# A change to a kernel

A Trainium2 kernel in raw Bass. Each change is traced through the code before it is run; then its result is given, and at the end why.

## The inputs

From the reference program:

~~~python
D_MODEL = 1024
BATCH = 1
SEQ = 2048
DEPTH = 1
HEAD_DIM = 64
ATTN_GROUPS = ((128, 1), (512, 4), (2048, 16))
N_ATTN_GROUPS = len(ATTN_GROUPS)
HEADS_PER_GROUP = 8
N_ATTN_HEADS = N_ATTN_GROUPS * HEADS_PER_GROUP
ATTN_OUT_WIDTH = HEADS_PER_GROUP * HEAD_DIM
QKV_WIDTH = 3 * N_ATTN_HEADS * HEAD_DIM
BLOCK = 128
REL_BUCKETS = 32
REL_MAX_DIST = 2048
SSM_WIDTH = D_MODEL // 2
SSM_GROUP = 16
SSM_GROUPS = SSM_WIDTH // SSM_GROUP
SSM_STATE = 64
IN_WIDTH = QKV_WIDTH + SSM_WIDTH + 2 * D_MODEL
N_EXPERTS = 32
TOP_K = 4
D_FF = D_MODEL
SWIGLU_LIMIT = 7.0
SWIGLU_ALPHA = 1.702
EPS = 1e-6
kernel_name = "hybrid_dilated_attn_s5_moe_block"
~~~

The reference program's inputs, by name, type and shape:

~~~text
x: float32 [1, 2048, 1024]
g_mix: float32 [1, 1024]
w_in: float32 [1, 1024, 7168]
q_gain: float32 [1, 3, 64]
k_gain: float32 [1, 3, 64]
rel_bias: float32 [32, 24]
ssm_a_re: float32 [1, 32, 64]
ssm_a_im: float32 [1, 32, 64]
ssm_log_dt: float32 [1, 32]
ssm_b_re: float32 [1, 32, 64, 16]
ssm_b_im: float32 [1, 32, 64, 16]
ssm_c_re: float32 [1, 32, 16, 64]
ssm_c_im: float32 [1, 32, 16, 64]
ssm_d: float32 [1, 512]
w_glu: float32 [1, 512, 512]
b_glu: float32 [1, 512]
w_attn_proj: float32 [1, 512, 1024]
w_ssm_proj: float32 [1, 512, 1024]
w_out: float32 [1, 1024, 1024]
g_ffn: float32 [1, 1024]
w_router: float32 [1, 1024, 32]
b_router: float32 [1, 32]
w_gate_up: float32 [1, 32, 1024, 2048]
b_gate_up: float32 [1, 32, 2048]
w_down: float32 [1, 32, 1024, 1024]
b_down: float32 [1, 32, 1024]
~~~

## The kernel

This version passes the check below. Parts that the changes do not touch are left out, as marked.

~~~python
import math
from contextlib import ExitStack
import numpy as np
import concourse.bass as bass
from concourse import mybir
ALU = mybir.AluOpType
ACT = mybir.ActivationFunctionType
AX = mybir.AxisListType
F32 = mybir.dt.float32
F32R = mybir.dt.float32r
I32 = mybir.dt.int32
U32 = mybir.dt.uint32
ds = bass.ds
P = 128
D = 1024
KD = D // P
S = 2048
NT = S // P
DH = 64
GROUPS = ((128, 1), (512, 4), (2048, 16))
HG = 8
AW = HG * DH
NFT = AW // P
QKV = 3 * len(GROUPS) * AW
EPS = 1e-6
CH = 512
# ... lines 27 to 30 left out
STEPS_W = 384
RW = DH + 2
SW = 512
SG, SC, SN = 32, 16, 64
# ... lines 35 to 52 left out
class Tools:
# ... lines 54 to 57 left out
    def sb(self, name, shape, dt=F32):
        return self.ctx.enter_context(self.nc.sbuf_tensor(f"{self.tag}_{name}", list(shape), dt))
    def ps(self, name, shape=(P, 512), dt=F32):
        return self.ctx.enter_context(self.nc.psum_tensor(f"{self.tag}_{name}", list(shape), dt))
# ... lines 62 to 72 left out
    def sems(self, names):
        return [self.sem(n) for n in names.split()]
# ... lines 75 to 86 left out
def make_constants(nc, ident, upper, ones):
    with ExitStack() as ctx:
        t_ = Tools(nc, ctx, "cst")
        filled, made = t_.sems("filled made")
# ... lines 91 to 102 left out
def project(nc, x, g_row, w_in, ident, ssm, rel_bias, onehot, prm, rho, s5_d, rows_d, rep_d, u_d, qkv_d, gate_d,
# ... lines 104 to 125 left out
    with ExitStack() as ctx:
        t_ = Tools(nc, ctx, "prj")
# ... lines 128 to 145 left out
        (g_in, ss_ready, ms_ready, rms_ready, rstd_ready, h_ready, turned, hh_ready, hl_ready, wh_ready, wl_ready,
         w_free, mm, o_ready, summed, sq_ready, hss_ready, hms_ready, hrms_ready, hrstd_ready) = t_.sems(
# ... lines 148 to 150 left out
        zeroed, pads_out = t_.sems("zeroed pads_out")
        (prm_in, dt_ready, step, decay_known, rho_ready, tab_ready, hot_in, negated, rows_mm, rows_saved,
         rows_out, rep_out) = t_.sems("prm_in dt_ready step decay_known rho_ready tab_ready hot_in negated rows_mm rows_saved "
                             "rows_out rep_out")
        cpad_out = [t_.sem(f"cpad_out{z}") for z in range(2)]
        (c_in, step_p, blocks_ready, cpad_ready, inm_ready, in_turned, first_mm, inT_saved, first_saved, inT_out,
         first_out, step_f) = t_.sems("c_in step_p blocks_ready cpad_ready inm_ready in_turned first_mm inT_saved first_saved inT_out "
# ... lines 158 to 172 left out
        rows = [t[0:HG, at:at + STEPS_W] for t, at in ((xt[2], 0), (xt[2], 512), (gb, 0))]
# ... lines 174 to 188 left out
        before = [sum(k == Q for k in kinds[:n]) for n in range(len(kinds) + 1)]
# ... lines 190 to 194 left out
        with nc.Block() as block:
# ... lines 196 to 235 left out
            def _(sp):
# ... lines 237 to 284 left out
                def store_rows():
                    sp.wait_ge(rows_saved, NG)
                    for g in range(NG):
                        sp.dma_start(rows_d[g * HG:(g + 1) * HG, :], rows[g]).then_inc(rows_out, 16)
# ... lines 289 to 416 left out
            def _(act):
# ... lines 418 to 430 left out
                def high(b):
                    for h in range(2):
                        act.wait_ge(turned, 2 * b + h + 1)
                        act.activation(hh[:, 4 * h:4 * h + 4, b * P:(b + 1) * P],
                                       pt[h][:, :].rearrange("p (k n) -> p k n", k=4), ACT.Copy).then_inc(hh_ready, 1)
                def split(s):
# ... lines 437 to 444 left out
                    act.activation(wh[:, s % RING, :], buf[:, :], ACT.Copy).then_inc(wh_ready, 1)
                def leave(n):
# ... lines 447 to 455 left out
                    else:
# ... lines 457 to 462 left out
                        act.activation(ot[n % OR][:, :], po[n % OB][:, :],
                                       ACT.Sigmoid if kind == GATE else ACT.Copy).then_inc(o_ready, 1)
# ... lines 465 to 474 left out
                for m in range(NM):
                    for t in range(NT):
# ... lines 477 to 488 left out
                        if (m, t) == (MAPS, 9):
                            act.wait_ge(decay_known, 1)
                            act.activation(rho[:, :], lre, ACT.Exp, scale=float(TS)).then_inc(rho_ready, 1)
                leave(NM * NT - 1)
            @block.vector
            def _(dve):
# ... lines 495 to 512 left out
                def low(b):
                    for h in range(2):
                        part = (slice(None), slice(4 * h, 4 * h + 4), slice(b * P, (b + 1) * P))
                        dve.wait_ge(hh_ready, 2 * b + h + 1)
                        tt(hl[part], pt[h][:, :].rearrange("p (k n) -> p k n", k=4), hh[part].bitcast(F32),
                           ALU.subtract).then_inc(hl_ready, 1)
                def split(s):
                    dve.wait_ge(wh_ready, s + 1)
                    tt(wl[:, s % RING, :], landed(s)[0][:, :], wh[:, s % RING, :].bitcast(F32), ALU.subtract).then_inc(
                        wl_ready, 1)
                def leave(n):
# ... lines 524 to 531 left out
                    tsc(hms[:, z, :], hss[:, z, :], 1.0 / DH, EPS, ALU.mult, ALU.add).then_inc(hms_ready, 1)
# ... lines 533 to 539 left out
                    tt(ot[n % OR][:, :].rearrange("p (h d) -> p h d", h=HG),
                       po[n % OB][:, :].rearrange("p (h d) -> p h d", h=HG),
                       hrstd[:, z, :].unsqueeze(2).to_broadcast([P, HG, DH]), ALU.mult).then_inc(o_ready, 1)
                go = Steps(dve, step)
                def cmul(re, im, ar, ai, b_r, b_i, t):
# ... lines 545 to 548 left out
                    tt(re, t[0], t[1], ALU.subtract)
                    go(tt(im, t[2], t[3], ALU.add))
                def square(re, im, a, b, t):
# ... lines 552 to 554 left out
                    tt(re, t[0], t[1], ALU.subtract)
                    go(tsc(im, t[2], 2.0, None, ALU.mult))
                def maps():
                    t4 = vv[8:12]
                    one, two = slice(0, PAIRS), slice(PAIRS, 2 * PAIRS)
# ... lines 560 to 581 left out
                    for _ in range(HALVINGS):
# ... lines 583 to 585 left out
                        tt(vv[4], t4[0], t4[1], ALU.subtract)
# ... lines 587 to 598 left out
                    for dst, (f0, b0), (f1, b1), op in ((br, (fr, br0), (fi, bi0), ALU.subtract),
# ... lines 600 to 625 left out
                def table(b):
                    ct, sn = tabs[b % 2]
                    q = slice(b * BP, (b + 1) * BP)
# ... lines 629 to 642 left out
                def bias_rows():
# ... lines 644 to 646 left out
                    for g in range(NG):
                        dve.wait_ge(rows_mm, g + 1)
                        dve.tensor_copy(rows[g], pt[g % 2][0:HG, 0:STEPS_W]).then_inc(rows_saved, 1)
                def blocks(p):
                    for h in range(2):
                        rows, cols = slice(SN * h, SN * (h + 1)), slice(SC * h, SC * (h + 1))
                        dve.tensor_copy(bblk[p % 2][rows, 0, cols], br[rows, p, :]).then_inc(blocks_ready, 1)
                        tsc(bblk[p % 2][rows, 1, cols], bi[rows, p, :], -1.0, None, ALU.mult).then_inc(blocks_ready, 1)
                def save_pair(p):
# ... lines 656 to 668 left out
                    if p + 2 < PAIRS:
                        blocks(p + 2)
# ... lines 671 to 675 left out
                low(0)
# ... lines 677 to 680 left out
                low(1)
                for m in range(NM):
                    for t in range(NT):
                        n = m * NT + t
                        if m == 0 and 0 < t < NT - 1:
                            mean(t + 1)
                            normalise(t + 1)
                            low(t + 1)
# ... lines 689 to 699 left out
                        if (m, t) == (BIAS, 6):
# ... lines 701 to 703 left out
                            blocks(0)
                            blocks(1)
                leave(NM * NT - 1)
def s5(nc, u_d, ident, rho, s5_d, y_out, loads):
# ... lines 708 to 713 left out
    with ExitStack() as ctx:
        t_ = Tools(nc, ctx, "s5")
# ... lines 716 to 728 left out
        ps_t = t_.ps("t", (P, 4, P))
        ps_x = [t_.ps(f"x{z}", (P, 2, 2, NC)) for z in range(2)]
        ps_y = [t_.ps(f"y{z}", (P, 2, W)) for z in range(2)]
        ps_o = [t_.ps(f"o{z}", (P, 4, NC)) for z in range(2)]
        next_in, half_in, half_ordered = t_.sems("next_in half_in half_ordered")
# ... lines 734 to 736 left out
        (ordered, zeroed, u_turned, u8_ready, x_mm, x_saved, step_v, rotated, scanned, st_ready, y_mm, y_saved, o_turned,
         o_saved) = t_.sems(
            "ordered zeroed u_turned u8_ready x_mm x_saved step_v rotated scanned st_ready y_mm y_saved o_turned "
            "o_saved")
        with nc.Block() as block:
            @block.sync
            def _(sp):
                tokens = u_d.rearrange("(p j) c -> p j c", j=TS)
                def load_tok(f):
                    parts = 2 if f == 0 else 1
                    for part in range(parts):
                        cols = slice(f * P + part * P // parts, f * P + (part + 1) * P // parts)
                        sp.dma_start(tok[:, :, cols], tokens[:, :, cols]).then_inc(half_in if part else tok_in[f], 16)
                def load_maps(b):
                    q = slice(b * BP, (b + 1) * BP)
# ... lines 752 to 758 left out
                def load_outputs(b):
                    q = slice(b * BP, (b + 1) * BP)
# ... lines 761 to 768 left out
                def store(b):
                    sp.wait_ge(o_saved, 4 * (b + 1))
# ... lines 771 to 810 left out
            def _(pe):
# ... lines 812 to 824 left out
                def chunk_states(p):
# ... lines 826 to 831 left out
                    for r in range(2):
                        for h in range(2):
                            rows = slice(SN * h, SN * (h + 1))
                            for k in range(KT):
                                last = pe.matmul(ps_x[q // 2][rows, q % 2, r, :], inT[b % 2][:, q, k, r, rows],
# ... lines 837 to 867 left out
                def turn_outputs(b):
                    pe.wait_ge(y_saved, BP * b + BP)
                    for n in range(4):
                        i = 4 * b + n
                        if i >= 2:
                            pe.wait_ge(o_saved, i - 1)
# ... lines 874 to 886 left out
            def _(act):
                def save_inputs(p):
# ... lines 889 to 892 left out
                    act.activation(u8[b % 2][:, q, :, :, :].rearrange("p h k n -> p (h k) n"), ps_t[:, :, :],
                                   ACT.Copy).then_inc(u8_ready, 1)
                def save_states(b, n):
# ... lines 896 to 898 left out
                    act.activation(xs[:, 2 * n:2 * n + 2, :, :], ps_x[n][:, :, :, :], ACT.Copy).then_inc(x_saved, 1)
# ... lines 900 to 918 left out
            def _(dve):
                tt, stt = dve.tensor_tensor, dve.scalar_tensor_tensor
                go = Steps(dve, step_v)
                def scan(b):
                    z = b % 2
                    ct, sn = tab[z][:, 0, :, :], tab[z][:, 1, :, :]
                    q = slice(b * BP, (b + 1) * BP)
# ... lines 926 to 937 left out
                    go(tt(z_in[:, 1, :, :], rt[2], rt[3], ALU.subtract))
# ... lines 939 to 947 left out
                    for h in range(2):
                        rows = slice(SN * h, SN * (h + 1))
                        tt(st[z][rows, h, 0, :, 1:], rt[0][rows, :, 0:n], rt[1][rows, :, 0:n], ALU.subtract)
                        last = stt(st[z][rows, h, 1, :, 1:], rt[2][rows, :, 0:n], -1.0, rt[3][rows, :, 0:n], ALU.mult,
                                   ALU.subtract)
# ... lines 953 to 956 left out
                def save_yT(b):
                    if b >= 2:
                        dve.wait_ge(y_stored[b % 2], 16 * (b // 2))
                    for n in range(4):
                        i = 4 * b + n
                        dve.wait_ge(o_turned, i + 1)
                        dve.tensor_copy(yT[b % 2][:, :].rearrange("p (n j) -> p j n", j=TS)[:, 4 * n:4 * n + 4, :],
                                        ps_o[i % 2][:, :, :]).then_inc(o_saved, 1)
# ... lines 965 to 970 left out
def bucket_onehot():
    hot = np.zeros((BUCKETS + 1, len(GROUPS), STEPS_W), np.float32)
# ... lines 973 to 980 left out
        hot[bucket[inside], g, np.nonzero(inside)[0]] = 1.0
        hot[BUCKETS, g] = np.where(inside, 0.0, MASKED)
    return hot
def shifted_bias(rep_d, g):
    return bass.AP(rep_d.tensor, rep_d.offset + g * HG * STEPS_W + P - 1,
                   [[len(GROUPS) * HG * STEPS_W - 1, P], [STEPS_W, HG], [1, 2 * P]])
def attention(nc, qkv_d, gains, rep_d, ident, pieces, spare, early, rows0, y_src, att_d):
    NB, PR = 6, 3
    AO = 4
    blocks = [(0, b * P, 1, b == 0) for b in range(NT)]
    blocks += [(1, b * 4 * P + r, 4, b == 0) for r in range(4) for b in range(NT // 4)]
    blocks += [(2, r, 16, True) for r in range(16)]
    NBL = len(blocks)
    PB = HG // 2
    NU = NBL * PB
    with ExitStack() as ctx:
        t_ = Tools(nc, ctx, "att")
        bias = [early[:, :].rearrange("p (h s) -> p h s", h=HG)]
# ... lines 999 to 1022 stand in the diff
            return n < NBL and not blocks[n][3]
        kept = [sum(goes_on(m + 1) for m in range(n)) for n in range(NBL + 1)]
        with nc.Block() as block:
            @block.sync
            def _(sp):
                def load(n):
                    g, row, step, _ = blocks[n]
                    if n >= NB:
                        sp.wait_ge(pv_mm, PB * (n - NB + 2))
                    sp.dma_start(blk[n % NB][:, :, :], qkv_d[g, row:row + (P - 1) * step + 1:step, :, :]).then_inc(
                        blk_in[n % NB], 16)
                def load_bias(g):
                    sp.dma_start(bias[g][:, :, :], shifted_bias(rep_d, g)).then_inc(bias_in[g], 16)
                for n in range(1, NB - 1):
                    load(n)
                for g in range(1, len(GROUPS)):
                    load_bias(g)
                for n in range(NBL):
                    if n + NB - 1 < NBL:
                        load(n + NB - 1)
                    if n % 2 == 0 and n // 2 < len(pieces):
                        r = n // 2
                        if r >= PR:
                            sp.wait_ge(low, r - PR + 1)
                        sp.dma_start(raw[r % PR][:, :], pieces[r][0]).then_inc(raw_in[r % PR], 16)
                    if n == NT + 1:
                        sp.wait_ge(s_read, 2 * PB * NT)
                        sp.dma_start(early[:, :].rearrange("p (k n) -> p k n", n=CH), y_src).then_inc(y0_in, 16)
                    g, row, step, _ = blocks[n]
                    sp.wait_ge(o_saved, n + 1)
                    sp.dma_start(att_d[g, row:row + (P - 1) * step + 1:step, :],
                                 ao[n % AO][:, :, :].rearrange("p h w -> p (h w)")).then_inc(ao_out[n % AO], 16)
                sp.wait_ge(y0_in, 16)
                for z in range(AO):
# ... lines 1057 to 1071 stand in the diff
                        pool.wait_ge(raw_in[r % PR], 16 * (r // PR) + 16)
                        pool.tensor_copy(h, raw[r % PR][:, :]).then_inc(high, 1)
                        pool.wait_ge(high, r + 1)
                        pool.tensor_tensor(l, raw[r % PR][:, :], h.bitcast(F32), ALU.subtract).then_inc(low, 1)
            @block.tensor
            def _(pe):
# ... lines 1078 to 1089 stand in the diff
                def scores(u):
# ... lines 1091 to 1113 stand in the diff
                    n, j = divmod(u, PB)
                    k0 = first(n) // P
                    pe.wait_ge(pt_ready, u + 1)
                    if j == 0 and n >= 2:
                        pe.wait_ge(o_saved, n - 1)
                    for e in range(2):
                        cols = slice((2 * j + e) * DH, (2 * j + e + 1) * DH)
                        for k in range(k0, 2):
                            last = pe.matmul(ob[n % 2][:, cols], ppT[u % 3][:, e, k * P:(k + 1) * P],
                                             blk[(n - 1 + k) % NB][:, 2, cols], start=(k == k0), stop=(k == 1))
                    last.then_inc(pv_mm, 1)
                turn_q(0)
                turn_k(0)
                for step in range(NU + 3):
                    n, j = divmod(step, PB)
                    if step < NU:
                        scores(step)
                    if n + 1 < NBL:
                        if j == 0:
                            turn_q(n + 1)
                        elif j == 2:
                            turn_k(n + 1)
                    if 0 <= step - 2 < NU:
                        turn_p(step - 2)
                    if 0 <= step - 3:
# ... lines 1139 to 1150 stand in the diff
                    for e in range(2):
                        h = 2 * j + e
                        act.wait_ge(s_read, 2 * u + e + 1)
                        if e == 0 and u >= 3:
                            act.wait_ge(t_mm, u - 2)
                        act.activation(pp[u % 3][:, e, off:], sc[u % 3][:, e, off:], ACT.Exp, bias=ao[n % AO][:, h, DH:DH + 1],
                                       scale=-1.0, accum_out=ao[n % AO][:, h, DH + 1:DH + 2]).then_inc(p_ready, 1)
                def save_o(n):
                    act.wait_ge(pv_mm, PB * (n + 1))
# ... lines 1160 to 1170 stand in the diff
            @block.vector
            def _(dve):
# ... lines 1173 to 1183 stand in the diff
                    if j == 0 and n and blocks[n][0] != blocks[n - 1][0]:
                        dve.wait_ge(bias_in[blocks[n][0]], 16)
                    if j == 0 and n >= AO:
                        dve.wait_ge(ao_out[n % AO], 16 * (n // AO))
                    dve.wait_ge(s_mm, u + 1)
                    if u >= 3:
# ... lines 1190 to 1196 stand in the diff
                    off = first(u // PB)
# ... lines 1198 to 1210 stand in the diff
def mix(nc, ident, yT_d, att_d, gate_d, weights, b_glu, w_out, spare, early, rows0, x_rows, mixed_d):
    KA = AW // P
    NO = D // P
    NG = len(GROUPS)
    COMBINE_AT, TURN_AT, SPLIT_AT = ((2, 3, 4, 5), (0, 1, 3, 4)), ((3, 4, 5, 6), (1, 3, 4, 5)), (1, 0)
    GLU_AT = {2: (0, 1), 4: (2, 3)}
    GATED_AT, LOAD_AT = (3, 5), ((2, 3, 4, 5), (1, 2, 4, 5))
    GR, MR, OB = 3, 3, 4
    with ExitStack() as ctx:
        t_ = Tools(nc, ctx, "mix")
        ring = [t_.sb(f"ring{r}", [P, 2, CH]) for r in range(GR)]
        gh, gl, wsh, wsl, wah, wal = weights
        bg = t_.sb("bg", [P, KA])
        a_at, c_at, m_at = KA * CH, KA * CH + 2 * NG * HG * RW, KA * CH + 2 * NG * HG * RW + 2 * AW
        y = early[:, :].rearrange("p (k n) -> p k n", k=KA)
        yh, yl, ah, al = ([t_.sb(f"{n}{z}", [P, KA, CH], F32R) for z in range(2)] for n in ("yh", "yl", "ah", "al"))
        sg = [spare[:, z * CH:(z + 1) * CH] for z in range(2)]
        mx = [rows0[:, r * CH:(r + 1) * CH] for r in range(MR)]
        tb = [t_.sb(f"tb{z}", [P, CH]) for z in range(2)]
        a = [[spare[:, a_at + n * HG * RW:a_at + (n + 1) * HG * RW].rearrange("p (h w) -> p h w", h=HG)
              for n in range(z * NG, (z + 1) * NG)] for z in range(2)]
        low, den, rden = ([spare[:, at + z * HG:at + (z + 1) * HG] for z in range(2)]
                          for at in (2 * CH + 2 * HG * n for n in range(3)))
        dif, wgt, part = ([spare[:, at + z * NG * HG:at + (z + 1) * NG * HG].rearrange("p (g h) -> p g h", g=NG)
                           for z in range(2)] for at in (2 * CH + 6 * HG + 2 * NG * HG * n for n in range(3)))
        comb, (m1, m2) = ([spare[:, at + n * AW:at + (n + 1) * AW] for n in range(2)] for at in (c_at, m_at))
        pg = [t_.ps(f"g{z}") for z in range(2)]
        pt = [t_.ps(f"t{z}", (P, NFT, P)) for z in range(2)]
        po = [t_.ps(f"o{z}") for z in range(OB)]
# ... lines 1240 to 1242 left out
        (bg_in, y_in, yh_ready, yl_ready, glu_mm, sig, gated, y2h_ready, y2l_ready, step, added,
         dif_ready, w_ready, combined, turned, ah_ready, al_ready, mm, weighed_a, weighed_b, mx_ready, wo_in) = t_.sems(
            "bg_in y_in yh_ready yl_ready glu_mm sig gated y2h_ready y2l_ready step added "
            "dif_ready w_ready combined turned ah_ready al_ready mm weighed_a weighed_b mx_ready wo_in")
        with nc.Block() as block:
# ... lines 1248 to 1306 left out
            def _(pe):
                def turn(n):
# ... lines 1309 to 1311 left out
                    for f in range(NFT):
                        last = pe.transpose(pt[n % 2][:, f, :], comb[n % 2][:, f * P:(f + 1) * P], ident[:, :])
                    last.then_inc(turned, 1)
                def glu(c, parts):
                    z = c % 2
                    for f in parts:
                        if KA * c + f >= 2:
                            pe.wait_ge(sig, KA * c + f - 1)
                        for k in range(KA):
                            if f == 0:
                                pe.wait_ge(yl_ready, KA * c + k + 1)
                            for w, x in ((gh, yh), (gh, yl), (gl, yh)):
                                last = pe.matmul(pg[f % 2][:, :], w[:, k, f * P:(f + 1) * P], x[z][:, k, :],
                                                 start=(k == 0 and w is gh and x is yh), stop=(k == KA - 1 and w is gl))
                        last.then_inc(glu_mm, 1)
                def product(c, o, j):
# ... lines 1328 to 1334 left out
                    for k in range(KA):
                        if o == 0 and j == 0:
                            pe.wait_ge(y2l_ready, KA * c + k + 1)
                        for w, x in ((wh, xh), (wh, xl), (wl, xh)):
                            last = pe.matmul(po[b][:, :], w[:, k, o * P:(o + 1) * P], x[z][:, k, :],
                                             start=(k == 0 and w is wh and x is xh), stop=(k == KA - 1 and w is wl))
# ... lines 1341 to 1359 left out
            def _(act):
                def split_y(c):
# ... lines 1362 to 1365 left out
                    for k in range(KA):
                        act.activation(yh[c % 2][:, k, :], y[:, k, :], ACT.Copy).then_inc(yh_ready, 1)
# ... lines 1368 to 1372 left out
                def split_gated(c):
                    act.wait_ge(glu_mm, KA * c + KA)
                    for k in range(KA):
                        act.wait_ge(gated, KA * c + k + 1)
                        act.activation(yh[c % 2][:, k, :], y[:, k, :], ACT.Copy).then_inc(y2h_ready, 1)
# ... lines 1378 to 1382 left out
                def save(n):
                    act.wait_ge(turned, n + 1)
                    act.activation(ah[n // NBLK % 2][:, :, n % NBLK * P:(n % NBLK + 1) * P], pt[n % 2][:, :, :],
                                   ACT.Copy).then_inc(ah_ready, 1)
# ... lines 1387 to 1430 left out
            def _(dve):
                tt = dve.tensor_tensor
                def split_y(c):
                    for k in range(KA):
                        dve.wait_ge(yh_ready, KA * c + k + 1)
                        tt(yl[c % 2][:, k, :], y[:, k, :], yh[c % 2][:, k, :].bitcast(F32), ALU.subtract).then_inc(yl_ready, 1)
# ... lines 1437 to 1439 left out
                def split_gated(c):
                    for k in range(KA):
                        dve.wait_ge(y2h_ready, KA * c + k + 1)
                        tt(yl[c % 2][:, k, :], y[:, k, :], yh[c % 2][:, k, :].bitcast(F32), ALU.subtract).then_inc(
                            y2l_ready, 1)
                chain = Steps(dve, step)
                def compare(n):
                    z = n % 2
                    dve.wait_ge(a_in[z], 16 * NG * (n // 2) + 16 * NG)
                    m = [x[:, :, DH] for x in a[z]]
                    chain(tt(low[z][:, :], m[0], m[1], ALU.min))
                    chain(tt(low[z][:, :], low[z][:, :], m[2], ALU.min))
                    for g in range(NG):
                        last = tt(dif[z][:, g, :], low[z][:, :], m[g], ALU.subtract)
                    last.then_inc(dif_ready, 1)
                def combine(n):
                    z = n % 2
                    dve.wait_ge(w_ready, n + 1)
                    for g in range(NG):
                        last = tt(part[z][:, g, :], wgt[z][:, g, :], a[z][g][:, :, DH + 1], ALU.mult)
# ... lines 1460 to 1463 left out
                    chain(tt(part[z][:, :, :], wgt[z][:, :, :], rden[z][:, :].unsqueeze(1).to_broadcast([P, NG, HG]),
                             ALU.mult))
                    def weighted(dst, g):
                        return tt(dst[:, :].rearrange("p (h d) -> p h d", h=HG), a[z][g][:, :, 0:DH],
                                  part[z][:, g, :].unsqueeze(2).to_broadcast([P, HG, DH]), ALU.mult)
# ... lines 1469 to 1476 left out
                def save(n):
                    part_ = (slice(None), slice(None), slice(n % NBLK * P, (n % NBLK + 1) * P))
                    z = n // NBLK % 2
                    dve.wait_ge(ah_ready, n + 1)
                    tt(al[z][part_], pt[n % 2][:, :, :], ah[z][part_].bitcast(F32), ALU.subtract).then_inc(al_ready, 1)
                def weighed(t):
# ... lines 1483 to 1487 left out
                    tt(tb[t % 2][:, :], po[2 * t % OB][:, :], ring[r][:, 1, :], ALU.mult).then_inc(weighed_b, 1)
# ... lines 1489 to 1534 left out
            def _(pool):
                t_.clear_used(pool)
                for t in range(NCH * NO):
                    pool.wait_ge(weighed_b, t + 1)
                    pool.wait_ge(weighed_a, t + 1)
                    pool.tensor_tensor(mx[t % MR][:, :], mx[t % MR][:, :], tb[t % 2][:, :], ALU.add).then_inc(mx_ready, 1)
def route(nc, x, mixed_d, w, early, g_row, w_router, b_router, ident, upper, ones, acc_d, h2_d, slots_d,
          table_d):
    with ExitStack() as ctx:
        t_ = Tools(nc, ctx, "rt")
# ... lines 1545 to 1566 left out
        both, upto, before, above = (t_.sb(n, [P, NK, NE]) for n in ("both", "upto", "before", "above"))
        row, ei, nth, kind, own, later, whole, at, pair = (t_.sb(n, [P, 1]) for n in (
            "row", "ei", "nth", "kind", "own", "later", "whole", "at", "pair"))
# ... lines 1570 to 1572 left out
        po = [[t_.ps(f"o{z}{h}") for h in range(2)] for z in range(2)]
        pt = [t_.ps(f"t{h}") for h in range(2)]
        pl, pr = t_.ps("l"), t_.ps("r")
# ... lines 1576 to 1579 left out
        (wh_ready, wl_ready, mh_ready, ml_ready, c_in, iot, mm, x1_ready, step, ms_ready, rms_ready, h2_ready, turned, h2T_ready, lg_mm, ex_in,
         ex_ready, mask_ready, rank_mm, rank_read, pay_ready, pay_free, sc_out, cnt_mm, fin, tab_out) = t_.sems(
            "wh_ready wl_ready mh_ready ml_ready c_in iot mm x1_ready step ms_ready rms_ready h2_ready turned h2T_ready lg_mm ex_in "
            "ex_ready mask_ready rank_mm rank_read pay_ready pay_free sc_out cnt_mm fin tab_out")
        rows = lambda ap, t: ap[ds(t * P, P), :]
        with nc.Block() as block:
            @block.sync
            def _(sp):
                def load(t, z):
                    sp.dma_start(mt[z][:, :].rearrange("p (k n) -> p k n", k=KD),
                                 mixed_d[:, :, ds(t * P, P)]).then_inc(x_in[z], 16)
                    sp.dma_start(xt[z][:, :], rows(x, t)).then_inc(x_in[z], 16)
# ... lines 1592 to 1601 left out
            def _(act):
# ... lines 1603 to 1606 left out
                def normalise(t, z):
                    act.wait_ge(ms_ready, t + 1)
                    act.activation(rms[:, :], ms[:, :], ACT.Sqrt).then_inc(rms_ready, 1)
                    act.dma_start(rows(acc_d, t), x1[z][:, :]).then_inc(x1_out[z], 16)
                    act.wait_ge(h2_ready, t + 3)
                    act.dma_start(rows(h2_d, t), h2[z][:, :]).then_inc(h2_out[z], 16)
                def save(t):
                    for h in range(2):
# ... lines 1615 to 1617 left out
                        act.activation(h2T[:, 4 * h:4 * h + 4, :], pt[h][:, :].rearrange("p (k n) -> p k n", k=4),
                                       ACT.Copy).then_inc(h2T_ready, 1)
# ... lines 1620 to 1623 left out
                def split(t, i, z, first=False):
# ... lines 1625 to 1628 left out
                    act.activation(mh[z][:, :], mt[z][:, :], ACT.Copy).then_inc(mh_ready, 1)
# ... lines 1630 to 1636 left out
                for k in range(KD):
                    act.activation(wh[:, k, :], w[:, k, :], ACT.Copy).then_inc(wh_ready, 1)
# ... lines 1639 to 1657 left out
            def _(pe):
                pe.sem_inc(lg_mm, 1)
                pe.sem_inc(turned, 2)
                def project(t, z, h, first=False, between=None):
# ... lines 1662 to 1664 left out
                    for k in range(KD):
                        if first:
                            pe.wait_ge(wl_ready, k + 1)
                        if between is not None:
                            between(k)
                        for m, wp in ((mh, wh), (mh, wl), (ml, wh)):
                            last = pe.matmul(po[z][h][:, :], m[z][:, k * P:(k + 1) * P], wp[:, k, h * 512:(h + 1) * 512],
                                             start=(k == 0 and m is mh and wp is wh), stop=(k == KD - 1 and m is ml))
# ... lines 1673 to 1740 left out
            def _(dve):
# ... lines 1742 to 1764 left out
                def split(t, z):
                    dve.wait_ge(mh_ready, t + 1)
                    tt(ml[z][:, :], mt[z][:, :], mh[z][:, :].bitcast(F32), ALU.subtract).then_inc(ml_ready, 1)
# ... lines 1768 to 1802 left out
                for k in range(KD):
                    dve.wait_ge(wh_ready, k + 1)
                    tt(wl[:, k, :], w[:, k, :], wh[:, k, :], ALU.subtract).then_inc(wl_ready, 1)
# ... lines 1806 to 1870 left out
def experts(nc, ident, w_gu, b_gu, w_down, b_down, h2_d, acc_d, slots_d, table_d):
# ... lines 1872 to 1874 left out
    with ExitStack() as ctx:
        t_ = Tools(nc, ctx, "ex")
# ... lines 1877 to 1899 left out
        (tab_in, sl0_in, b_in, bd_in, wgh_ready, wgl_ready, wdh_ready, wdl_ready, gu_mm, down_mm, gu_read, act_ready, gate_read, sig,
         part_ready, lower, prod, at_step, turned, xh_ready, xl_ready, sl_in, g_in, cur_ready, b_ready, y_ready, y_scaled, y_out,
         y_free, pos_ready, lim_in, inside_ready, rows_in, rows_high, rows_split, own_ready, chosen_ready) = t_.sems(
# ... lines 1903 to 1925 left out
        with nc.Block() as block:
# ... lines 1927 to 2127 left out
            def _(act):
                ends = numbers(act)
                def split_gate_up(i, f, free=None):
# ... lines 2131 to 2133 left out
                    act.activation(flat(wgh[f % 2][:, :, :, :]), flat(wg[f % RAW][:, :, :, :]), ACT.Copy).then_inc(
                        wgh_ready, 1)
                def split_down(i, f, free=None):
# ... lines 2137 to 2139 left out
                    act.activation(wdh[f % 2][:, :], wd[f % RAW][:, :], ACT.Copy).then_inc(wdh_ready, 1)
                def save_x(i, nb, size=LARGE):
                    for b in range(nb):
                        g, h = divmod(b, 2)
                        act.wait_ge(turned, B6 * i + b + 1)
                        act.activation(xh[:, 4 * h:4 * h + 4, g * P:(g + 1) * P],
                                       turn_bank(b, size)[:, :].rearrange("p (k n) -> p k n", k=4),
                                       ACT.Copy).then_inc(xh_ready, counts_for(b, nb))
                def scale(done, g, ng):
                    act.wait_ge(cur_ready, done + 1)
                    act.wait_ge(y_ready, done * B6 + (2 * g + 2 if g < ng - 1 else B6))
                    act.activation(y[:, g, :], y[:, g, :], ACT.Copy, scale=cur[:, g, 1:2].bitcast(F32)).then_inc(
                        y_scaled, 1 if g < ng - 1 else 1 + G3 - ng)
                def weigh(i, size):
# ... lines 2154 to 2156 left out
                    for b in (2, 3, 0, 1):
                        g, h = divmod(b, 2)
                        m = P // 2 if stacked(g, size) else P
                        last = act.activation(y[0:m, g, h * 512:(h + 1) * 512], down[b][0:m, :], ACT.Copy,
                                              scale=cur[0:m, g, 1:2].bitcast(F32))
# ... lines 2162 to 2200 left out
                act.activation(biases_[0:2 * NE, :], bd[0:2 * NE, :], ACT.Copy).then_inc(rows_high, 1)
# ... lines 2202 to 2208 left out
            def _(dve):
# ... lines 2210 to 2212 left out
                def split_gate_up(s, z, r):
                    dve.wait_ge(wgh_ready, s + 1)
                    tt(flat(wgl[z][:, :, :, :]), flat(wg[r][:, :, :, :]), flat(wgh[z][:, :, :, :]).bitcast(F32),
                       ALU.subtract).then_inc(wgl_ready, 1)
                def split_down(s, z, r):
                    dve.wait_ge(wdh_ready, s + 1)
                    tt(wdl[z][:, :], wd[r][:, :], wdh[z][:, :].bitcast(F32), ALU.subtract).then_inc(wdl_ready, 1)
# ... lines 2220 to 2223 left out
                def save_x(i, nb, size=LARGE):
                    for b in range(nb):
# ... lines 2226 to 2228 left out
                        tt(xl[part], turn_bank(b, size)[:, :].rearrange("p (k n) -> p k n", k=4), xh[part].bitcast(F32),
                           ALU.subtract).then_inc(xl_ready, counts_for(b, nb))
                def tile(i, size):
# ... lines 2232 to 2239 left out
                    for f in range(NF):
# ... lines 2241 to 2262 left out
                        if stacked(nb // 2 - 1, size):
                            for a, b, t, c in ((0, tail, atl, 0), (tail, size, ath, P // 2)):
                                tt(t[z][:, a + c:b + c], at[z][:, a:b], ath[z][:, a:b].bitcast(F32),
                                   ALU.subtract).then_inc(act_ready, 1)
                        else:
                            tt(atl[z][:, w], at[z][:, w], ath[z][:, w].bitcast(F32), ALU.subtract).then_inc(act_ready, 2)
# ... lines 2269 to 2310 left out
                tt(biases_[NE:2 * NE, :], bd[NE:2 * NE, :], biases_[NE:2 * NE, :].bitcast(F32),
                   ALU.subtract).then_inc(rows_split, 1)
# ... lines 2313 to 2317 left out
def hybrid_layer(nc, a, acc_d):
# ... lines 2319 to 2333 left out
    with ExitStack() as outer:
# ... lines 2335 to 2337 left out
        with ExitStack() as over:
# ... lines 2339 to 2347 left out
            gains = [pt.sb(f"gain{n}", [P, len(GROUPS)]) for n in "qk"]
# ... lines 2349 to 2412 left out
~~~

## The check

Each version is built for the chip and then run in the instruction-level simulator with its race detector on. The run must end, and the outputs must be finite and agree with the reference within bounds. A version can fail by a data race, a semaphore race, a deadlock, NaN or inf, wrong values, a read of memory that it has not written, or a refusal by the build. The simulator fills memory that was never written with NaN and refuses most reads of bytes that still belong to an earlier tile. The race detector takes semaphore waits and drains, with what follows from them, as order. Queue order serves between TensorE's matmuls and transposes, except in the row-tile case below; on another engine it does not order a compute instruction's write after an earlier compute instruction's read, whatever the distance. It also counts as data races, when nothing orders them, two engines on one PSUM bank and 32-partition quadrant, reads included; two matmuls from different row tiles of one tiling mode into one bank and quadrant; and two Pool instructions in which different Q7 cores both read or both write the same 16 partitions, the cores being counted from each operand's start partition. A wait on an engine's compute instruction covers its earlier compute instructions. Most reads of SBUF or PSUM bytes last written under another tensor's name are refused, padding included.

## Change 1, to the kernel above

~~~diff
--- before.py
+++ after.py
@@ -999,24 +999,27 @@
         bias += [t_.sb(f"bias{g}", [P, HG, 2 * P]) for g in range(1, len(GROUPS))]
         blk = [rows0[:, :].rearrange("p (i n) -> p i n", i=3)]
         blk += [spare[:, r * 3 * AW:(r + 1) * 3 * AW].rearrange("p (i n) -> p i n", i=3) for r in range(NB - 1)]
-        qz = [t_.sb(f"qz{z}", [P, HG, P]) for z in range(2)]
-        kT = [t_.sb(f"kT{z}", [P, NFT, 2 * P]) for z in range(2)]
+        qh, ql = ([t_.sb(f"{n}{z}", [P, NFT, P], F32R) for z in range(2)] for n in ("qh", "ql"))
+        kh, kl = ([t_.sb(f"{n}{z}", [P, NFT, 2 * P], F32R) for z in range(2)] for n in ("kh", "kl"))
         sc = [t_.sb(f"sc{z}", [P, 2, 2 * P]) for z in range(3)]
         pp = [t_.sb(f"pp{z}", [P, 2, 2 * P]) for z in range(3)]
         ppT = [t_.sb(f"ppT{z}", [P, 2, 2 * P]) for z in range(3)]
         ao = [t_.sb(f"ao{z}", [P, HG, RW]) for z in range(AO)]
         raw = [t_.sb(f"raw{r}", [P, 2 * AW]) for r in range(PR)]
-        sb = [t_.ps(f"s{z}", (P, 2, 2 * P)) for z in range(3)]
-        tb = [t_.ps(f"t{z}", (P, 2, 2 * P)) for z in range(2)]
+        sb = [[t_.ps(f"s{z}{e}") for e in range(2)] for z in range(2)]
+        tb = t_.ps("t", (P, 2, 2 * P))
         ob = [t_.ps(f"o{z}") for z in range(2)]
         qk = t_.ps("qk", (P, NFT, P))
         blk_in = [t_.sem(f"blk_in{r}") for r in range(NB)]
         ao_out = [t_.sem(f"ao_out{z}") for z in range(AO)]
         raw_in = [t_.sem(f"raw_in{r}") for r in range(PR)]
         bias_in = [t_.sem(f"bias_in{g}") for g in range(len(GROUPS))]
-        (y0_in, gain_ready, high, low, zeros, q_turned, q_ready, k_turned, k_ready, k_kept, s_mm, s_read, p_ready, t_mm, pt_ready, pv_mm,
-         o_saved) = t_.sems("y0_in gain_ready high low zeros q_turned q_ready k_turned k_ready k_kept s_mm s_read p_ready t_mm "
-                            "pt_ready pv_mm o_saved")
+        (y0_in, gain_ready, high, low, q_turned, qh_ready, ql_ready, k_turned, kh_ready, kl_ready, k_kept, s_mm, s_read, p_ready,
+         t_mm, pt_ready, pv_mm, o_saved) = t_.sems(
+            "y0_in gain_ready high low q_turned qh_ready ql_ready k_turned kh_ready kl_ready k_kept s_mm s_read p_ready "
+            "t_mm pt_ready pv_mm o_saved")
+        def scores_at(u, e, off):
+            return sb[u % 2][e][:, off:2 * P]
         def first(n):
             return P if blocks[n][3] else 0
         def goes_on(n):
@@ -1057,15 +1060,14 @@
                     sp.wait_ge(ao_out[z], 16 * len(range(z, NBL, AO)))
             @block.gpsimd
             def _(pool):
-                for z in range(2):
-                    pool.memset(qz[z][:, :, :], 0.0).then_inc(zeros, 1)
                 t_.clear_used(pool)
                 for n in range(NBL):
                     if goes_on(n + 1):
-                        pool.wait_ge(k_ready, n + 1)
+                        pool.wait_ge(kl_ready, n + 1)
                         if n:
                             pool.wait_ge(s_mm, PB * n)
-                        pool.tensor_copy(kT[(n + 1) % 2][:, :, 0:P], kT[n % 2][:, :, P:2 * P]).then_inc(k_kept, 1)
+                        for t in (kh, kl):
+                            pool.tensor_copy(t[(n + 1) % 2][:, :, 0:P], t[n % 2][:, :, P:2 * P]).then_inc(k_kept, 1)
                     if n % 2 and n // 2 < len(pieces):
                         r = n // 2
                         _, h, l = pieces[r]
@@ -1078,12 +1080,12 @@
                 def turn_q(n):
                     if n:
                         pe.wait_ge(blk_in[n % NB], 16 * (n // NB) + (16 if n % NB else 0))
-                        pe.wait_ge(k_ready, n)
+                        pe.wait_ge(kl_ready, n)
                     for f in range(NFT):
                         last = pe.transpose(qk[:, f, :], blk[n % NB][:, 0, f * P:(f + 1) * P], ident[:, :])
                     last.then_inc(q_turned, 1)
                 def turn_k(n):
-                    pe.wait_ge(q_ready, 2 * n + 2)
+                    pe.wait_ge(ql_ready, n + 1)
                     for f in range(NFT):
                         last = pe.transpose(qk[:, f, :], blk[n % NB][:, 1, f * P:(f + 1) * P], ident[:, :])
                     last.then_inc(k_turned, 1)
@@ -1091,23 +1093,26 @@
                     n, j = divmod(u, PB)
                     off = first(n)
                     if j == 0:
-                        pe.wait_ge(k_ready, n + 1)
+                        pe.wait_ge(kl_ready, n + 1)
                         if not off:
-                            pe.wait_ge(k_kept, kept[n])
-                    if u >= 3:
-                        pe.wait_ge(s_read, 2 * (u - 3) + 2)
-                    for e in range(2):
-                        last = pe.matmul(sb[u % 3][:, e, off:], qz[n % 2][:, 2 * j + e, :], kT[n % 2][:, j, off:],
-                                         start=True, stop=True)
+                            pe.wait_ge(k_kept, 2 * kept[n])
+                    if u >= 2:
+                        pe.wait_ge(s_read, 2 * (u - 2) + 2)
+                    z = n % 2
+                    for q, k in ((qh, kh), (qh, kl), (ql, kh)):
+                        for e in range(2):
+                            rows = slice(DH * e, DH * e + DH)
+                            last = pe.matmul(scores_at(u, e, off), q[z][rows, j, :], k[z][rows, j, off:],
+                                             start=(q is qh and k is kh), stop=(q is ql))
                     last.then_inc(s_mm, 1)
                 def turn_p(u):
                     n = u // PB
                     pe.wait_ge(p_ready, 2 * u + 2)
-                    if u >= 2:
-                        pe.wait_ge(pt_ready, u - 1)
+                    if u:
+                        pe.wait_ge(pt_ready, u)
                     for e in range(2):
                         for k in range(first(n) // P, 2):
-                            last = pe.transpose(tb[u % 2][:, e, k * P:(k + 1) * P], pp[u % 3][:, e, k * P:(k + 1) * P],
+                            last = pe.transpose(tb[:, e, k * P:(k + 1) * P], pp[u % 3][:, e, k * P:(k + 1) * P],
                                                 ident[:, :])
                     last.then_inc(t_mm, 1)
                 def values(u):
@@ -1139,12 +1144,13 @@
                         values(step - 3)
             @block.scalar
             def _(act):
-                act.wait_ge(zeros, 2)
                 def save_q(n):
                     act.wait_ge(q_turned, n + 1)
-                    for e in range(2):
-                        rows = slice(DH * e, DH * e + DH)
-                        act.activation(qz[n % 2][rows, e:HG:2, :], qk[rows, :, :], ACT.Copy).then_inc(q_ready, 1)
+                    act.activation(qh[n % 2][:, :, :], qk[:, :, :], ACT.Copy).then_inc(qh_ready, 1)
+                def save_k(n):
+                    g = blocks[n][0]
+                    act.wait_ge(k_turned, n + 1)
+                    act.activation(kh[n % 2][:, :, P:2 * P], qk[:, :, :], ACT.Copy, scale=gains[1][:, g:g + 1]).then_inc(kh_ready, 1)
                 def probabilities(u):
                     n, j = divmod(u, PB)
                     off = first(n)
@@ -1160,11 +1166,15 @@
                     act.activation(ao[n % AO][:, :, 0:DH], ob[n % 2][:, :].rearrange("p (h d) -> p h d", h=HG),
                                    ACT.Copy).then_inc(o_saved, 1)
                 save_q(0)
+                act.wait_ge(gain_ready, 1)
+                save_k(0)
                 for u in range(NU):
                     n, j = divmod(u, PB)
                     probabilities(u)
                     if j == 0 and n + 1 < NBL:
                         save_q(n + 1)
+                    if j == 2 and n + 1 < NBL:
+                        save_k(n + 1)
                     if j == 3 and n:
                         save_o(n - 1)
                 save_o(NBL - 1)
@@ -1173,11 +1183,16 @@
                 dve.scalar_tensor_tensor(gains[1][:, :], gains[0][:, :], -(DH ** -0.5), gains[1][:, :], ALU.mult,
                                          ALU.mult).then_inc(gain_ready, 1)
                 dve.wait_ge(gain_ready, 1)
+                def save_q(n):
+                    dve.wait_ge(qh_ready, n + 1)
+                    dve.tensor_tensor(ql[n % 2][:, :, :], qk[:, :, :], qh[n % 2][:, :, :].bitcast(F32),
+                                      ALU.subtract).then_inc(ql_ready, 1)
                 def save_k(n):
                     g = blocks[n][0]
-                    dve.wait_ge(k_turned, n + 1)
-                    dve.tensor_scalar(kT[n % 2][:, :, P:2 * P], qk[:, :, :], gains[1][:, g:g + 1], None,
-                                      ALU.mult).then_inc(k_ready, 1)
+                    dve.wait_ge(kh_ready, n + 1)
+                    dve.scalar_tensor_tensor(kl[n % 2][:, :, P:2 * P], qk[:, :, :], gains[1][:, g:g + 1],
+                                             kh[n % 2][:, :, P:2 * P].bitcast(F32), ALU.mult,
+                                             ALU.subtract).then_inc(kl_ready, 1)
                 def add_bias(u):
                     n, j = divmod(u, PB)
                     off = first(n)
@@ -1190,7 +1205,7 @@
                         dve.wait_ge(p_ready, 2 * (u - 3) + 2)
                     for e in range(2):
                         h = 2 * j + e
-                        dve.tensor_tensor_reduce(sc[u % 3][:, e, off:], sb[u % 3][:, e, off:],
+                        dve.tensor_tensor_reduce(sc[u % 3][:, e, off:], scores_at(u, e, off),
                                                  bias[blocks[n][0]][:, h, off:], 1.0, MASKED, ALU.add, ALU.min,
                                                  ao[n % AO][:, h, DH:DH + 1]).then_inc(s_read, 1)
                 def save_p(u):
@@ -1198,13 +1213,16 @@
                     dve.wait_ge(t_mm, u + 1)
                     if u >= 3:
                         dve.wait_ge(pv_mm, u - 2)
-                    dve.tensor_copy(ppT[u % 3][:, :, off:], tb[u % 2][:, :, off:]).then_inc(pt_ready, 1)
+                    dve.tensor_copy(ppT[u % 3][:, :, off:], tb[:, :, off:]).then_inc(pt_ready, 1)
+                save_q(0)
                 save_k(0)
                 for step in range(NU + 2):
                     n, j = divmod(step, PB)
                     if step < NU:
                         add_bias(step)
-                    if j == 2 and n + 1 < NBL:
+                    if j == 1 and n + 1 < NBL:
+                        save_q(n + 1)
+                    if j == 3 and n + 1 < NBL:
                         save_k(n + 1)
                     if step >= 2:
                         save_p(step - 2)
~~~

### Trace

1. The hunks, in order.
- Allocation: `qz`, `kT` (F32) go; `qh`, `ql` [P,4,128] ×2 and `kh`, `kl` [P,4,256] ×2 come, all F32R. PSUM becomes `sb` 2×2 tensors, one `tb`, `ob` ×2, `qk`. Semaphores: `zeros`, `q_ready`, `k_ready` go; `qh_ready`, `ql_ready`, `kh_ready`, `kl_ready` come.
- Pool: the memsets go; two copies per kept block, gated on `kl_ready`.
- PE: `turn_q`, `turn_k` waits renamed; `scores` becomes six 64-row matmuls; `turn_p` uses one `tb`.
- ACT: `save_q` writes `qh`; new `save_k` writes `kh`; `gain_ready` wait added.
- DVE: `save_q` writes `ql`, `save_k` writes `kl`; places in the loop change; `add_bias` and `save_p` read the new banks.

2. PSUM space. `t_.ps(f"s{z}{e}")` defaults to (P,512) F32, one 2 KiB bank, so 4 banks; `tb` is 2·256·4 = 2048 B, one; `ob` two; `qk` 4·128·4 = 2048 B, one. The sum is 8 of 8.

3. SBUF space. Old q and k took 8192+8192 = 16384 B; new ones take 4·2048+4·4096 = 24576 B. The visible attention total is 24576 + bias 16384 + `sc`,`pp`,`ppT` 18432 + `ao` 8448 + `raw` 12288 = 80128 B.
Held outside: `spare` 30720 at least, `early` 8192, `rows0` 6144, weights 16384+65536 by the indices used, giving at least 207104 B; three 512 B constants and 24 B of gains bring at least 208664 of about 212,800, a margin of at most about 4.1 KB. `mix` takes the same outer buffers and itself needs `ring` 12288 + `bg` 16 + eight 8192 + `tb` 4096 = 81936 B, more than 80128. The outer allocation lines are left out, but the larger stage fits beside the same buffers.

4. Names and operands. The tuple and the string both run y0_in, gain_ready, high, low, q_turned, qh, ql, k_turned, kh, kl, k_kept, s_mm, s_read, p_ready, t_mm, pt_ready, pv_mm, o_saved: 18 against 18. `kl` uses `scalar_tensor_tensor` with `qk` as its only PSUM tensor and `kh` in SBUF, and the Trainium skill's PSUM page allows one PSUM input. Pool copies SBUF to SBUF. ACT's per-partition `scale` has the form `weigh` already uses with Copy.

5. Do two row tiles share a bank? `e=0` reads rows 0:64 and writes `sb[z][0]`; `e=1` reads rows 64:128 and writes `sb[z][1]`. Each tensor is a whole bank, so the two row tiles never meet in one. The TensorE page allows row tiles at 0 and 64 and says matmuls complete in program order; the check also lets the `s_mm` wait cover the earlier `e=0` matmuls.

6. Accumulation. Per `e` the order is qh·kh with start, qh·kl, ql·kh with stop. The interleaved groups are in different banks, so neither start clears the other's bits. For off=128 columns 128:256 are written and the same are read by `scores_at`.

7. Values. `qk[:, f, :]` holds head 2f in partitions 0:64 and 2f+1 in 64:128, so `q[z][rows, j, :]` is head 2j+e, as `h = 2*j + e` expects. `kl` is qk·gain − kh with the same gain as `kh`. Only ql·kl is dropped, a product of two rounding residues; the split is the one `project` uses.

8. Start-up. `turn_q(0)` gives `q_turned` 1; ACT gives `qh_ready` 1; DVE `save_q(0)` gives `ql_ready` 1, which frees `turn_k(0)`. DVE raised `gain_ready` earlier, so ACT's wait passes and `save_k(0)` gives `kh_ready` 1, then DVE `kl_ready` 1. `scores(0)` starts.

9. Does the loop stall? Step 0: `turn_q(1)` needs `kl_ready` 1, held. ACT runs `probabilities(0)`, then `save_q(1)`. DVE step 1: `add_bias(1)`, then `save_q(1)` with `qh_ready` 2. PE step 2: `scores(2)` needs `s_read` 2, then `turn_k(1)` needs `ql_ready` 2, available. ACT after `probabilities(2)` makes `kh_ready` 2. DVE step 3: `add_bias(3)` needs `s_mm` 4 from PE step 3, whose `s_read` 4 came from step 1; then `kl_ready` 2. PE step 4 `scores(4)` passes with `kl_ready` 2, `k_kept` 2, `s_read` 6.

10. A middle trip, block n. DVE step 4n+1 `save_q(n+1)` waits on ACT after `probabilities(4n)`, which needs `t_mm` 4n−2 from PE step 4n−1. ACT `save_o(n-1)` needs `pv_mm` 4n, from PE step 4n+2; its `pt_ready` 4n is raised by `save_p(4n-1)` at DVE step 4n+1, which needs only `t_mm` 4n from PE step 4n+1. All arrows point to earlier steps. At the end NBL is 48 and NU 192; n+1<48 stops saves and turns together, and `turn_p(191)` runs at step 193 with `save_p(191)` also at 193.

11. The single `tb`. `turn_p(u)` waits `pt_ready` ≥ u, so `save_p(u-1)` has read. That came at DVE step u+1 while PE is at step u+2, so no cycle; `save_p` waits `t_mm` u+1 before reading. Ordered both ways.

12. The two score banks. `scores(u)` waits `s_read` 2(u−2)+2, both reads of unit u−2 done before `sb[u%2]` is overwritten.

13. The `qk` bank now has ACT and DVE readers. DVE waits `qh_ready` or `kh_ready` first, so the reads do not overlap. `turn_k(n)` waits `ql_ready` n+1 and `turn_q(n)` waits `kl_ready` n; each follows DVE, which follows ACT.

14. Overwrites of q. `save_q(n+1)` writes block n−1's slot. Its `q_turned` n+2 comes from `turn_q(n+1)`, queued after `scores(4n)`, so all matmuls of block n−1 are covered; `ql` follows through `qh_ready`.

15. Overwrites of k. `save_k(n+1)` writes `kh[(n+1)%2]` columns 128:256, last read by block n−1 and by Pool's copy for block n. Its `k_turned` n+2 comes after `scores(4n)`, which waited `k_kept` 2·kept[n], including both copies made at Pool trip n−1 when block n continues; when it does not, there was none. Pool's write of columns 0:128 waits `s_mm` 4n, the end of block n−1's reads. Its source is ready by `kl_ready` n+1, which follows `kh_ready`.

16. Unwritten reads. With `zeros` gone no padding remains to be read: 64-row operands are fully written by the 128-partition saves. Columns 0:128 of k are read only where off=0, after Pool's copies. The body of `clear_used` is left out, but no memset order served it.

17. Weighing. No fault was found. The riskiest access is the pair of row-tiled F32R matmuls, closed by `sb[u % 2][e]` giving each row tile its own bank; the remaining doubt is a builder rule on F32R row tiles, on which the Trainium skill does not say. The forecast is that the version will pass.

Verdict before the run: it passes the check (chance of passing: 84 in 100).

### Result

The version passed the check. It also gave the right result on a Trainium2 chip.

## Why change 1 passed

A near version failed with a data race:

~~~text
PsumBankConflict: PSUM bank conflict (core 0): DVE READ(att_s0) and the earlier PE WRITE(att_s0) both use PSUM bank 0, partitions 0-31, and nothing orders them: the earlier instruction is PE instruction #6010 and engine DVE is only synchronized with PE instructions through #6001.
Prior Instruction I-12216 :  PE Matmult out=[dt.float32@att_s0_set+384:[[512, 128], [1, 128]]] in=[dt.float32r@att_kh0_set+384:[[1024, 64], [1, 128]], dt.float32r@att_ql0_set+128:[[512, 64], [1, 128]]] start_tensor_calc=False stop_tensor_calc=True tile_size=(64, 128) tile_position=(0, 0) 
[cut]
~~~

From that version to this one:

~~~diff
--- before.py
+++ after.py
@@ -1007,6 +1007,6 @@
         ao = [t_.sb(f"ao{z}", [P, HG, RW]) for z in range(AO)]
         raw = [t_.sb(f"raw{r}", [P, 2 * AW]) for r in range(PR)]
-        sb = [t_.ps(f"s{e}", (P, 2, 2 * P)) for e in range(2)]
-        tb = [t_.ps(f"t{z}", (P, 2, 2 * P)) for z in range(2)]
+        sb = [[t_.ps(f"s{z}{e}") for e in range(2)] for z in range(2)]
+        tb = t_.ps("t", (P, 2, 2 * P))
         ob = [t_.ps(f"o{z}") for z in range(2)]
         qk = t_.ps("qk", (P, NFT, P))
@@ -1020,5 +1020,5 @@
             "t_mm pt_ready pv_mm o_saved")
         def scores_at(u, e, off):
-            return sb[e][:, u % 2, off:]
+            return sb[u % 2][e][:, off:2 * P]
         def first(n):
             return P if blocks[n][3] else 0
@@ -1109,9 +1109,9 @@
                     n = u // PB
                     pe.wait_ge(p_ready, 2 * u + 2)
-                    if u >= 2:
-                        pe.wait_ge(pt_ready, u - 1)
+                    if u:
+                        pe.wait_ge(pt_ready, u)
                     for e in range(2):
                         for k in range(first(n) // P, 2):
-                            last = pe.transpose(tb[u % 2][:, e, k * P:(k + 1) * P], pp[u % 3][:, e, k * P:(k + 1) * P],
+                            last = pe.transpose(tb[:, e, k * P:(k + 1) * P], pp[u % 3][:, e, k * P:(k + 1) * P],
                                                 ident[:, :])
                     last.then_inc(t_mm, 1)
@@ -1214,5 +1214,5 @@
                     if u >= 3:
                         dve.wait_ge(pv_mm, u - 2)
-                    dve.tensor_copy(ppT[u % 3][:, :, off:], tb[u % 2][:, :, off:]).then_inc(pt_ready, 1)
+                    dve.tensor_copy(ppT[u % 3][:, :, off:], tb[:, :, off:]).then_inc(pt_ready, 1)
                 save_q(0)
                 save_k(0)
~~~

The easiest place to break is DVE reading the scores of unit u−1 while PE already writes unit u. `pe.wait_ge(s_read, 2 * (u - 2) + 2)` covers only the reads of unit u−2, so that overlap is allowed by design. It is safe because `sb[u % 2][e]` puts neighbouring units in different tensors of one full bank each.

The near version had the same depth but `sb[e][:, u % 2, off:]`, so both units shared bank `att_s0` for e=0. The message fits: PE writes `att_s0_set+384`, which is half 1 at column 128, from `att_ql0_set+128`, which is j=1, so u is odd. It is the stop matmul, `ql` with `kh`. The DVE read is cut off; it is likely that of unit u−1 in half 0. DVE was synchronized with PE only through #6001, before #6010.

The deciding rule is in the PSUM page and the message: two engines on one bank and 32-partition quadrant need an order, even at disjoint columns. No chip run of the near version is shown, though that page reports an error and wrong data for such pairs. The row tiles e=0 and e=1 had separate banks in both versions. Of the two extra score banks, one `tb` in place of two pays for one; the other was free, since the near version's tensors took seven of the eight banks.

The trace in hindsight. The forecast was right. Step 2's four score banks and step 12's wait decide it together, but no step says that DVE may read unit u−1 while PE writes unit u, and step 17 names the row tiles as the riskiest access.

Step 10 says `save_p(4n-1)` "needs only `t_mm` 4n"; it also waits `pv_mm` 4n−3, raised by `values(4n-4)` at PE step 4n−1. Its "All arrows point to earlier steps" also fails: that `t_mm` comes from PE step 4n+1, the same index. Step 12's "two score banks" is false: there are four, two per unit.

Step 3 rested on left-out outer allocations. The pass settles that space and the build's acceptance of the F32R row tiles.

To carry over. To carry over, when PSUM tiles are rearranged under a wait that lets one engine write unit u while another reads unit u−1, check that the two units lie in different banks or different 32-partition quadrants, not merely in different columns.
